# A change to a kernel

A Trainium2 kernel in raw Bass. Each change is traced through the code before it is run; then its result is given, and at the end why.

## The inputs

From the reference program:

~~~python
D_MODEL = 1024
BATCH = 1
SEQ = 512
DEPTH = 1
HG_HEADS = 8
HG_HEAD_DIM = 128
HG_WIDTH = HG_HEADS * HG_HEAD_DIM
HG_CHUNK = 64
LRU_WIDTH = D_MODEL
LRU_HEADS = 8
LRU_HEAD_DIM = LRU_WIDTH // LRU_HEADS
LRU_CONV = 4
LRU_C = 8.0
CONV_WIDTH = D_MODEL
CONV_KERNEL = 31
N_BRANCH = 3
D_FF = 2816
MIX_COLS = (4 * HG_WIDTH) + (2 * LRU_WIDTH) + (2 * CONV_WIDTH) + (N_BRANCH * D_MODEL)
_first_inputs = first_inputs
_narrow_inputs = first_inputs
GRID_W = 64
CTX_LEN = 256
A_HEADS = 8
A_HEAD_DIM = 64
D_A = A_HEADS * A_HEAD_DIM
LORA_W = 64
LORA_A = 64
LORA_G = 128
B_HEADS = 8
B_HEAD_DIM = 64
D_B = B_HEADS * B_HEAD_DIM
WIN_H = 8
WIN_W = 16
N_EXPERTS = 16
N_GROUPS = 4
EXPERTS_PER_GROUP = N_EXPERTS // N_GROUPS
TOP_K = 2
D_EXPERT = 512
RMS_EPS = 1e-6
GN_EPS = 64e-5
IN_SPLITS = (D_A, D_A, D_A, 2 * LORA_W, 2 * LORA_A, LORA_G, D_B, D_B, D_B, D_MODEL, D_MODEL)
IN_COLS = sum(IN_SPLITS)
IN_OFFSETS = tuple(int(o) for o in np.cumsum(IN_SPLITS)[:-1])
def setup_inputs(seed=0):
    out = dict(first_inputs(seed))
    for name, value in second_inputs(seed + 1).items():
        if name != "x":
            out[name + "_2"] = value
    return out
def setup_inputs(seed=0):
    import zlib
    import numpy as np
    out = dict(_drawn_inputs(seed))
    spreads = {}
    factors = {'cv_dw_b': 3.132,
     'cv_ln_g': 4.837,
     'cv_ln_b': 4.827,
     'ctx_2': 8.0,
     'c_ctx_2': 8.0,
     'mod_b_2': 8.0,
     'norm1_g_2': 8.0,
     'norm2_g_2': 37.686,
     'rw_w0_2': 43.512,
     'rw_w_lora_b_2': 64.0,
     'rw_a0_2': 64.0,
     'rw_a_lora_b_2': 64.0,
     'rw_k_k_2': 64.0,
     'rw_k_a_2': 64.0,
     'rw_r_k_2': 3.138,
     'rw_ln_g_2': 64.0,
     'rw_ln_b_2': 64.0,
     'na_q_g_2': 8.0,
     'na_k_g_2': 8.0,
     'na_rpb_2': 8.0,
     'proj_b_2': 7.306,
     'router_bias_2': 8.0}
    for name, (base, spread) in spreads.items():
        noise = np.random.default_rng([zlib.crc32(name.encode()), seed]).standard_normal(out[name].shape)
        drawn = base * np.exp(spread * noise) if base else spread * noise
        out[name] = jnp.asarray(drawn.astype(out[name].dtype))
    for name, factor in factors.items():
        out[name] = (out[name] * factor).astype(out[name].dtype)
    return out
~~~

## The kernel

This version passes the check below. Parts that the changes do not touch are left out, as marked.

~~~python
from contextlib import ExitStack
import numpy as np
import concourse.bass as bass
from concourse import mybir
ALU = mybir.AluOpType
ACT = mybir.ActivationFunctionType
AX = mybir.AxisListType
F32 = mybir.dt.float32
U32 = mybir.dt.uint32
F32R = mybir.dt.float32r
P = 128
T = 512
TC = 256
TA = T + TC
# ... lines 15 to 18 left out
HEADS = 8
SLAB = 8
RING = 4
# ... lines 22 to 49 left out
N_SLABS = _at
# ... lines 51 to 57 left out
    def __init__(self, sem, names, base=0):
        self.sem, self.names, self.base = sem, names.split(), base
        assert len(set(self.names)) == len(self.names)
    def at(self, unit, name):
        return unit * len(self.names) + (self.base + self.names.index(name) + 1)
# ... lines 63 to 66 left out
        self.sem = sem
        self.value = {mark: n + 1 for n, mark in enumerate(marks)}
        assert len(self.value) == len(marks)
    def at(self, name, unit):
        return self.value[name, unit]
    def end(self):
        return len(self.value)
def hybrid_block_kernel(nc, stream, par, x_t, mod_w, c_rows, vbias, gate_w, masks, ctx_t, rpb, router_w, lora, experts, spill, gates_dram, xs_dram, ys_dram, out):
    ctx = ExitStack()
    with ctx:
# ... lines 77 to 91 left out
        ones = sb("ones", [P, P])
# ... lines 93 to 119 left out
        psum = ctx.enter_context(nc.psum_tensor("psum", [P, 8, T], F32))
# ... lines 121 to 177 left out
        def keep_clock(pe, bank, n):
            for _ in range(n):
                pe.matmul(psum[:, bank, 0:P], ones[:, :], ones[:, :], start=True, stop=True, skip_group_check=True)
# ... lines 181 to 201 left out
        def start_pool(pool):
            pool.memset(ones[:, :], 1.0).then_inc(const_ready, 1)
# ... lines 204 to 236 left out
        def stream_sync(sp):
# ... lines 238 to 241 left out
            last = N_SLABS // RING * RING
# ... lines 243 to 538 left out
        def hgrn_values(pe, g):
            for s in range(4):
                w_high, w_low = use_split(pe, f"hv{g}", s)
                for c in range(4):
# ... lines 543 to 545 left out
                    for kk in range(2):
                        k = 2 * s + kk
                        cols = slice(4 * kk, 4 * kk + 4)
                        pe.matmul(psum[:, 4 + c, :], xh1[:, k, at], w_low[:, cols, :], start=k == 0, stop=False, skip_group_check=True)
                        pe.matmul(psum[:, 4 + c, :], xh1[:, k, at], w_high[:, cols, :], start=False, stop=False, skip_group_check=True)
                        ins = pe.matmul(psum[:, 4 + c, :], xn_r[:, k, at], w_high[:, cols, :], start=False, stop=k == DT - 1,
                                        skip_group_check=True)
# ... lines 553 to 572 left out
        def hgrn_intra(pe, h):
# ... lines 574 to 602 left out
            pe.matmul(psum[:, 5, :], ones[:, :], ho, start=True, stop=True).then_inc(hi.sem, 1)
# ... lines 604 to 618 left out
        def hgrn_act(act):
# ... lines 620 to 633 left out
            def softplus(h):
# ... lines 635 to 637 left out
                act.activation(hl1, he1, ACT.Ln, bias=ones[:, 0:1]).then_inc(s, 1)
            def forget(h, count):
                act.wait_ge(hv.sem, hv.at(h - 1, "t1"))
# ... lines 641 to 644 left out
                act.activation(he1, he1, ACT.Ln, bias=ones[:, 0:1], scale=lb[:, 0, h:h + 1]).then_inc(s, count)
            def head(h):
                last = h == HEADS - 1
# ... lines 648 to 659 left out
                act.activation(hkdT, psum[:, 4, :], ACT.Copy).then_inc(s, 3 if last else 1)
                if not last:
# ... lines 662 to 668 left out
                if not last:
# ... lines 670 to 672 left out
                act.activation(ho, psum[:, 4, :], ACT.Square).then_inc(s, 7 if last else 1)
                if not last:
# ... lines 675 to 695 left out
        def hgrn_dve(dve):
# ... lines 697 to 713 left out
            def forget(h, count):
# ... lines 715 to 720 left out
                own("t1")
# ... lines 722 to 732 left out
            def head(h):
                last = h == HEADS - 1
# ... lines 735 to 776 left out
                scores(7, 11 if last else 1)
                if not last:
# ... lines 779 to 863 left out
        def lru_pe(pe):
            pe.sem_inc(lp.sem, lp.base)
            keep_clock(pe, 7, 28)
# ... lines 867 to 870 left out
        def ln_mean_pe(pe):
            keep_clock(pe, 7, 13)
            for j in range(DT):
                pe.wait_ge(late, DT * (LATE - 1) + j + 1)
                ins = pe.matmul(psum[:, 6, :], ones[:, :], y_cv[:, j, :], start=j == 0, stop=j == DT - 1)
            ins.then_inc(ln_pe.sem, 1)
        def ln_var_pe(pe):
            keep_clock(pe, 7, 22)
            for j in range(DT):
                pe.wait_ge(ln_act.sem, ln_act.at(0, f"q{j}"))
                ins = pe.matmul(psum[:, 7, :], ones[:, :], lnsq[:, j, :], start=j == 0, stop=j == DT - 1)
            ins.then_inc(ln_pe.sem, 1)
        def lru_act(act):
# ... lines 884 to 886 left out
            def channels(j, last):
                b = lambda n: pv[:, bass.ds(j + (PAR_AT["b_mix"] + n * DT), 1)]
                done = lambda n: act.wait_ge(slab_used, j * 4 + (SLAB_AT["lru"] + n))
                ahead = (lambda n: split_hi(act, "merge", n)) if last else (lambda n: split_hi(act, "lru", 4 + n, j, 4))
# ... lines 891 to 944 left out
        def lru_dve(dve):
# ... lines 946 to 950 left out
            def channels(j, last):
                own = lambda name: dve.wait_ge(s, lv.at(j, name))
                tap = lambda name, t: pv[:, bass.ds(j + (PAR_AT[name] + t * DT), 1)]
                ahead = (lambda n: split_lo(dve, "merge", n)) if last else (lambda n: split_lo(dve, "lru", 4 + n, j, 4))
# ... lines 955 to 1029 left out
        def merge_pe(pe):
            for n in range(STEPS):
# ... lines 1032 to 1035 left out
                elif n == 0:
                    pe.wait_ge(la.sem, la.at(DT - 1, "lg"))
                elif n == 1:
# ... lines 1039 to 1057 left out
            for m in range(DT):
                pe.wait_ge(resid_ready, DT + m - 1)
                w = use_split(pe, "mix_out", m)
                if m == 0:
                    keep_clock(pe, 6, 12)
# ... lines 1063 to 1071 left out
        def merge_act(act):
            def next_slab(j):
                if j < 2 * STEPS:
                    split_hi(act, "merge", j)
                elif j < 2 * STEPS + 4:
# ... lines 1077 to 1142 left out
        Z = mem[:, 0:23 * TA].rearrange("p (n t) -> p n t", t=TA)
# ... lines 1144 to 1170 left out
        def mod_and_norms_pe(pe):
            keep_clock(pe, 2, 12)
            norm_pe(pe, 4)
            keep_clock(pe, 2, 6)
            for j in range(DT):
                pe.wait_ge(cn_act.sem, cn_act.at(0, f"q{j}"))
                ins = pe.matmul(psum[:, 5, 0:TC], ones[:, :], sqc[:, j, :], start=j == 0, stop=j == DT - 1)
            ins.then_inc(cn_pe, 1)
            keep_clock(pe, 2, 18)
# ... lines 1180 to 1244 left out
        def qk_square(act, n):
# ... lines 1246 to 1250 left out
            if n < 4:
                src = Z[:, NORMED[n], 0:T]
            else:
                src = Z[:, NORMED[n], :]
# ... lines 1255 to 1263 left out
        def qk_norm(dve, n):
# ... lines 1265 to 1268 left out
            z = Z[:, NORMED[n], 0:T] if n < 4 else Z[:, NORMED[n], :]
            dve.scalar_tensor_tensor(z, z, col("q_g") if n < 4 else col("k_g"), rstd, ALU.mult, ALU.mult).then_inc(qk_dve.sem, 1)
        def block2_pe(pe):
            for t in range(23):
# ... lines 1273 to 1288 left out
                if t == 1:
                    keep_clock(pe, 2, 24)
# ... lines 1291 to 1294 left out
            for s in range(4):
                w_high, w_low = use_split(pe, "v2", s)
                for tt in range(6):
                    at = slice(tt % 4 * P, tt % 4 * P + P)
                    high, low = (xh2, xn_r) if tt < 4 else (hch, hcl)
                    for kk in range(2):
                        k = 2 * s + kk
                        cols = slice(4 * kk, 4 * kk + 4)
                        pe.matmul(psum[:, tt, :], high[:, k, at], w_low[:, cols, :], start=k == 0, stop=False, skip_group_check=True)
                        pe.matmul(psum[:, tt, :], high[:, k, at], w_high[:, cols, :], start=False, stop=False, skip_group_check=True)
                        ins = pe.matmul(psum[:, tt, :], low[:, k, at], w_high[:, cols, :], start=False, stop=k == DT - 1,
                                        skip_group_check=True)
# ... lines 1307 to 1311 left out
        def block2_act(act):
# ... lines 1313 to 1322 left out
            for t in range(23):
                act.wait_ge(slab_used, SLAB_AT["in2"] + t + 1)
                act.activation(Z[:, IN2[t], 0:T], psum[:, t % 2, :], ACT.Copy).then_inc(in2_act, 1)
# ... lines 1326 to 1344 left out
        def block2_dve(dve):
# ... lines 1346 to 1368 left out
            for t in range(23):
                if IN2[t] in BOTH:
                    u = t - 4
                    dve.wait_ge(slab_used, SLAB_AT["in2"] + t + 1)
                    dve.tensor_copy(Z[:, IN2[t], T:TA], psum[:, 2 + u % 2, 0:TC]).then_inc(in2_dve, 1)
# ... lines 1374 to 1437 left out
        def na_pe(pe):
            def scores(g):
# ... lines 1440 to 1448 left out
                q = [Z[r, 15 + p, qt * P:(qt + 1) * P] for r in of_head]
                for hh, r in enumerate(of_head):
                    pe.matmul(psum[:, hh, :], q[hh], Z[r, 19 + p, 0:T], start=True, stop=True)
                for hh, r in enumerate(of_head):
                    pe.matmul(psum[:, 2 + hh, 0:TC], q[hh], Z[r, 19 + p, T:TA], start=True, stop=True).then_inc(na_p.sem, 1)
# ... lines 1454 to 1462 left out
            def values(g):
# ... lines 1464 to 1468 left out
                for kt in range(6):
                    for hh in range(2):
                        first = pair(g) * P + 64 * hh
                        ins = pe.matmul(psum[64 * hh:64 * hh + 64, 6, 0:P], vB[:, kt, first:first + 64], pT[:, hh, kt * P:(kt + 1) * P],
                                        start=kt == 0, stop=kt == 5, skip_group_check=True)
# ... lines 1474 to 1492 left out
        def na_act(act):
# ... lines 1494 to 1504 left out
            for g in range(UNITS):
# ... lines 1506 to 1511 left out
                elif g // 2 + 3 < GATES:
# ... lines 1513 to 1554 left out
        L = 64
# ... lines 1556 to 1563 left out
        both = lambda v: v.rearrange("p (d q t) -> p d q t", d=2, q=4)
        half = lambda v, d: bd(v[:, 4 * L * d:4 * L * (d + 1)])
        kap, rho = [take(W8, "b") for _ in range(3)], [take(W8, "b") for _ in range(3)]
        bt, kt = take(W8, "b"), take(W8, "b")
        AT = [take(W8, "a") for _ in range(2)]
        XX = [take(2 * W8, "a") for _ in range(2)]
        CT, R1, R2 = ([take(W8, "a") for _ in range(2)] for _ in range(3))
        kT, bT, vt = ([take(W8, "b") for _ in range(2)] for _ in range(3))
        st = [take(W8, "a") for _ in range(2)]
        Ym, Gs, Us = take(W8, "a"), take(W8, "a"), take(W8, "a")
# ... lines 1574 to 1586 left out
        plast = [take(8, "a") for _ in range(3)]
        wlo = [shared[:, 1408 + n * T:1408 + (n + 1) * T] for n in range(2)]
        wg = wlo[0].rearrange("p (a c) -> p a c", a=2)
        knt = mem[:, 15 * TA:15 * TA + 4 * TA].rearrange("p (q t) -> p q t", q=4)
        NCH = 12
        LV = range(1, 6)
        emits = lambda c: c >= 4
        first_sum = lambda c: 4 <= c < 8
        second_sum = lambda c: c >= 8
# ... lines 1596 to 1602 stand in the diff
                self.sem = sem(name)
                self.value = {}
                for c in range(NCH):
                    for n in names(c):
                        self.value[c, n] = len(self.value) + 1
            def at(self, c, n):
                return self.value[c, n]
            def end(self):
                return len(self.value)
# ... lines 1612 to 1618 stand in the diff
        act_s = Marks("rwkv_act_state", lambda c: ("G", "U") + (("y0", "y1") if first_sum(c) else ()))
        dve_p = Marks("rwkv_dve_decay", lambda c: "t0 t1 cs0 ka0 cs1 ka1 kd0 bt0 kd1 bt1 pl0 pl1".split())
        dve_m = Marks("rwkv_dve_pairs", lambda c: ("XT", "X", "CT", "R1", "R2") if emits(c) else ("XT", "X", "CT"))
        dve_l = Marks("rwkv_dve_levels", lambda c: [f"{n}{l}{d}" for l in LV for n in ("ym", "x") + (("t",) if l < 5 else ()) for d in range(2)])
        dve_s = Marks("rwkv_dve_state", lambda c: (("z", "zz") if c + 1 < NCH else ()) + (("y0", "y1") if second_sum(c) else ()))
        pool_p = Marks("rwkv_pool_decay", lambda c: (("tb0", "ex0", "tb1", "ex1") if c else ("ex0", "ex1", "tb0", "tb1")) + ("kap0", "kap1") + (("rho0", "rho1") if emits(c) else ())
# ... lines 1625 to 1631 left out
        def first_token(c, d):
            if emits(c):
                return (c - 4) * L if d == 0 else T - L - (c - 4) * L
            return T + c * L if d == 0 else TA - L - c * L
        def seq(base, c, d):
            o = first_token(c, d)
            src = kkn if base is None else Z[:, base:base + 4, :]
# ... lines 1639 to 1642 left out
        def rwkv_pool(pool):
# ... lines 1644 to 1646 left out
            pool.memset(st[0], 0.0).then_inc(filled, 1)
# ... lines 1648 to 1654 left out
            for c in range(NCH):
                for d in range(2):
                    if c:
                        pool.wait_ge(act_p.sem, act_p.at(c, f"sg{d}"))
                        pool.wait_ge(dve_p.sem, dve_p.at(c - 1, f"bt{d}"))
                        pool.tensor_tensor(half(tb, d), seq(None, c, d), bd(sgb[d][:, 4 * L:8 * L]), ALU.mult).then_inc(pool_p.sem, 1)
                    pool.wait_ge(dve_p.sem, dve_p.at(c, f"cs{d}"))
# ... lines 1662 to 1668 left out
                for d in range(2):
                    pool.wait_ge(act_p.sem, act_p.at(c, f"pe{d}"))
                    if c >= 3 and d == 0:
                        pool.wait_ge(pe_s.sem, pe_s.at(c - 3, "y" if emits(c - 3) else "Z"))
                    pool.tensor_tensor(half(kap[c % 3], d), seq(None, c, d), half(pexc, d), ALU.mult).then_inc(pool_p.sem, 1)
                if emits(c):
                    for d in range(2):
                        pool.tensor_tensor(half(rho[c % 3], d), seq(0, c, d), half(pinc, d), ALU.mult).then_inc(pool_p.sem, 1)
                for d in range(2):
                    pool.wait_ge(dve_p.sem, dve_p.at(c, f"kd{d}"))
                    if c and d == 0:
                        pool.wait_ge(pe_m.sem, pe_m.at(c - 1, "R1" if emits(c - 1) else "kT"))
                    pool.tensor_tensor(half(kt, d), half(tk, d), half(pinv, d), ALU.mult).then_inc(pool_p.sem, 1)
            rwkv_out_pool(pool)
        def lora_in_act(act, c):
            if c:
                act.wait_ge(pe_w.sem, pe_w.at(c - 1, "w1"))
            for d in range(2):
                o = first_token(c, d)
                rows = slice(64 * d, 64 * d + 64)
                ins = act.activation(lw_c[rows, 0:L], Z[rows, 12, o:o + L], ACT.Tanh)
            ins.then_inc(act_w.sem, 1)
        def rwkv_act(act):
            s = kn_act.sem
            def sigmoid_in(c, d):
                act.wait_ge(dve_p.sem, dve_p.at(c, f"t{d}"))
# ... lines 1695 to 1697 left out
            def decays(c, d):
                act.wait_ge(dve_p.sem, dve_p.at(c, f"cs{d}"))
                if c:
                    act.wait_ge(dve_p.sem, dve_p.at(c - 1, f"pl{d}"))
# ... lines 1702 to 1706 left out
            def state_copy(c, name, bank, dst):
                act.wait_ge(pe_s.sem, pe_s.at(c, name))
                act.activation(dst, psum[:, bank(c), :], ACT.Copy).then_inc(act_s.sem, 1)
            def y_copy(c):
                if first_sum(c):
                    act.wait_ge(pe_s.sem, pe_s.at(c, "y"))
                    for d in range(2):
                        act.activation(y_chunk(c, d), half(psum[:, 7, :], d), ACT.Copy).then_inc(act_s.sem, 1)
            def unit(c):
                if c >= 2:
                    act.wait_ge(pe_s.sem, pe_s.at(c - 2, "U"))
                eye = two_ident.unsqueeze(1).unsqueeze(1).to_broadcast([P, 2, 4, L])
                act.activation(XX[c % 2].rearrange("p (d w q t) -> p d w q t", d=2, w=2, q=4)[:, :, 1, :, :], eye, ACT.Copy).then_inc(act_m.sem, 1)
            def pair_copy(c, name, dst):
                act.wait_ge(pe_m.sem, pe_m.at(c, name))
                act.activation(dst[c % 2], psum[:, M_BANK[name], :], ACT.Copy).then_inc(act_m.sem, 1)
            lora_in_act(act, 0)
# ... lines 1724 to 1737 left out
            lora_in_act(act, 1)
# ... lines 1739 to 1741 left out
            pair_copy(0, "kT", kT)
            pair_copy(0, "bT", bT)
            sigmoid_in(1, 0)
            sigmoid_in(1, 1)
            decays(1, 0)
            decays(1, 1)
            lora_in_act(act, 2)
            for c in range(NCH):
                more, next_too = c + 1 < NCH, c + 2 < NCH
                if c:
# ... lines 1752 to 1758 stand in the diff
                if next_too:
                    sigmoid_in(c + 2, 0)
                    sigmoid_in(c + 2, 1)
                    decays(c + 2, 0)
                if more:
                    pair_copy(c + 1, "kT", kT)
                if c:
                    y_copy(c - 1)
                if more:
# ... lines 1768 to 1778 stand in the diff
            ROWS = (slice(0, 64), slice(64, 128))
            tile_ = lambda v, n: v[:, n * L:(n + 1) * L]
            ACROSS, ALONG = 1, 0
            def tiles(n, bank, *terms, start=None, at=None, wide=L):
                first = n * L if at is None else at
                for i, (way, lhs, rhs) in enumerate(terms):
                    for h in range(2):
                        r, o = ROWS[h], ROWS[h ^ way]
                        ins = pe.matmul(psum[o, bank, first:first + wide], lhs(n)[r], rhs(n)[r],
                                        start=i == 0 if start is None else start, stop=i == len(terms) - 1, skip_group_check=True)
                return ins
            of = lambda v: lambda n: tile_(v, n)
            eye = lambda n: two_ident
            X_of = lambda c: lambda n: tile_(XX[c % 2], n + 4 * (n // 4))
            XT_of = lambda c: lambda n: tile_(XX[c % 2], n + 4 * (n // 4) + 4)
            ALL, LOW, HIGH = range(8), range(4), range(4, 8)
            turned_half = lambda tile, l, h: tile.rearrange("p (b h t) -> p b h t", h=2, t=2 ** l)[:, :, h, :]
            def beside(first, ones, first_done, second, twos, second_done=None):
                for i in range(max(len(ones), len(twos))):
                    if i < len(ones):
                        one = first(ones[i])
                    if i < len(twos):
                        two = second(twos[i])
                one.then_inc(first_done.sem, 1)
                if second_done is not None:
                    two.then_inc(second_done.sem, 1)
            def alone(first, ones, done):
# ... lines 1806 to 1819 stand in the diff
                            r = ROWS[d]
                            src = lw_c[r, 0:L] if m == 0 else Z[r, 13, o:o + L]
                            ins = pe.matmul(psum[:, 2 + d, (4 * m + q) * L:(4 * m + q + 1) * L], wlo[m][r, q * P:(q + 1) * P], src,
                                            start=True, stop=True)
                            if m == 1 and q == 3:
                                ins.then_inc(pe_w.sem, 1)
            def pair_AT(c):
                for d in range(2):
                    W(dve_p, c, f"bt{d}")
                W(pool_p, c, "kap1")
                if c:
                    W(dve_m, c - 1, "R2") if emits(c - 1) else W(act_m, c - 1, "kT")
                return lambda n: tiles(n, M_BANK["AT"], (ACROSS, of(bt), of(kap[c % 3])))
            def pair_CT(c):
                W(pool_p, c, "kt1")
                if c:
                    W(act_m, c - 1, "vt")
                return lambda n: tiles(n, M_BANK["CT"], (ACROSS, of(kt), of(kap[c % 3])))
            def pair_kT(c):
# ... lines 1839 to 1846 stand in the diff
                W(dve_m, c, "CT")
                return lambda n: tiles(n, M_BANK["R1"], (ACROSS, of(kt), of(rho[c % 3])))
            def pair_R2(c):
                W(act_m, c, "kT")
                return lambda n: tiles(n, M_BANK["R2"], (ACROSS, of(bt), of(rho[c % 3])))
            def pair_vt(c):
                W(dve_m, c, "R1" if emits(c) else "CT")
                v = lambda n: Z[:, 8 + n % 4, first_token(c, n // 4):first_token(c, n // 4) + L]
                return lambda n: tiles(n, M_BANK["vt"], (ACROSS, v, eye))
            def level_Y(c, l, d):
                if l == 1:
                    W(act_m, c, "AT")
                    W(dve_m, c, "X")
# ... lines 1860 to 1864 left out
                return lambda n: tiles(n, d, (ALONG, of(AT[c % 2]), changed), at=n % 4 * 32, wide=32)
            def level_W(c, l, d):
                W(dve_l, c, f"ym{l}{d}")
                last_rows = lambda n: turned_half(XT_of(c)(n), l, 1 - d)
                product = lambda n: Yc[:, n * 32:(n + 1) * 32]
                def one(n):
                    if l == 5:
                        return tiles(4 * d + n, d, (ALONG, of(Ym), last_rows), at=n * 32, wide=32)
                    return tiles(4 * d + n, d, (ALONG, XT_of(c), product), at=n * 32, wide=32)
                return one
            def state_G_old(c):
                if c:
                    W(dve_s, c - 1, "zz")
                if c < LAST_C and emits(c - 1):
                    W(act_s if first_sum(c - 1) else dve_s, c - 1, "y1")
                if c == LAST_C:
                    W(dve_m, c, "R2")
                return lambda n: tiles(n, G_BANK(c), (ACROSS, of(kap[c % 3]), of(st[c % 2])), start=n == 0)
            def state_G_new(c):
                W(act_m, c, "vt")
                W(dve_m, c, "CT")
                W(pe_s, c, "Gs")
                return lambda n: tiles(n, G_BANK(c), (ALONG, of(CT[c % 2]), of(vt[c % 2])), start=False)
            def state_U(c):
# ... lines 1889 to 1915 stand in the diff
            def level_Ys(c, l, other=None, done=None):
                for d in range(2):
                    y = level_Y(c, l, d)
                    if other is None:
                        alone(y, (LOW, HIGH)[d], pe_l)
                    else:
                        beside(y, (LOW, HIGH)[d], pe_l, other, (LOW, HIGH)[d], done if d else None)
# ... lines 1923 to 1926 left out
            lora_pe(0)
            for t in range(4):
                pe.wait_ge(kn_act.sem, kn_act.at(0, f"s{t}"))
                if KN_BANK[t] == 2:
                    W(dve_p, 0, "t1")
# ... lines 1932 to 1934 left out
            keep_clock(pe, 0, 48)
            pe.wait_ge(filled, FILLS["reset"])
            pe.wait_ge(kn_dve.sem, kn_dve.end(1))
            alone(pair_AT(0), ALL, pe_m)
            alone(pair_CT(0), ALL, pe_m)
            lora_pe(1)
            alone(pair_kT(0), ALL, pe_m)
            alone(pair_bT(0), ALL, pe_m)
            for c in range(NCH):
# ... lines 1944 to 1961 stand in the diff
                if more:
                    a = pair_AT(n)
                    beside(w, LOW, pe_l, a, LOW)
                    w = level_W(c, 2, 1)
                    beside(w, LOW, pe_l, a, HIGH, pe_m)
                    level_Ys(c, 3, pair_CT(n), pe_m)
                else:
                    alone(w, LOW, pe_l)
# ... lines 1970 to 1975 stand in the diff
                    beside(w, LOW, pe_l, z, LOW)
                    w = level_W(c, 3, 1)
                    beside(w, LOW, pe_l, z, HIGH, pe_s)
                else:
                    alone(w, LOW, pe_l)
                    alone(level_W(c, 3, 1), LOW, pe_l)
                if more:
                    level_Ys(c, 4, pair_kT(n), pe_m)
# ... lines 1984 to 2000 stand in the diff
                    level_Ys(c, 5)
                if r:
                    other = pair_R2(n)
                    w = level_W(c, 5, 0)
                    beside(w, LOW, pe_l, other, LOW)
                    w = level_W(c, 5, 1)
                    beside(w, LOW, pe_l, other, HIGH, pe_m)
                elif more:
                    alone(level_W(c, 5, 0), LOW, pe_l)
                    alone(level_W(c, 5, 1), LOW, pe_l)
                else:
                    w = level_W(c, 5, 0)
# ... lines 2013 to 2023 stand in the diff
            out_gate_pe(pe, 0)
            out_gate_pe(pe, 1)
            rwkv_out_pe(pe)
        def rwkv_dve(dve):
            s = kn_dve.sem
            W = lambda n: dve.wait_ge(s, kn_dve.at(0, n))
# ... lines 2030 to 2040 left out
            def logits(c, d):
                wait(pe_w, c, f"w{d}")
                if c:
                    wait(pool_p, c - 1, f"ex{d}")
                    wait(dve_p, c - 1, f"ka{d}")
                dve.tensor_tensor(sgb[d].rearrange("p (n t) -> p n t", n=8), psum[:, 2 + d, :].rearrange("p (n t) -> p n t", n=8),
                                  wab[:, d, :].unsqueeze(2).to_broadcast([P, 8, L]), ALU.add).then_inc(dve_p.sem, 1)
            def cumulate(c, d):
# ... lines 2049 to 2053 left out
                if d:
                    dve.tensor_tensor_scan(cs[:, ::-1], reset, sw[:, ::-1], 0.0, ALU.mult, ALU.add).then_inc(dve_p.sem, 1)
                else:
                    dve.tensor_tensor_scan(cs, reset, sw, 0.0, ALU.mult, ALU.add).then_inc(dve_p.sem, 1)
            def key_mix(c, d):
                if c:
                    wait(pool_p, c - 1, f"kt{d}")
                dve.scalar_tensor_tensor(half(tk, d), a_of(d), -1.0, col("k_a", 0, 4).unsqueeze(2).to_broadcast([P, 4, L]),
                                         ALU.add, ALU.mult).then_inc(dve_p.sem, 1)
            def key_out(c, d):
                wait(dve_p, c, f"ka{d}")
                dve.scalar_tensor_tensor(half(tk, d), half(tk, d), 1.0, seq(4, c, d), ALU.add, ALU.mult).then_inc(dve_p.sem, 1)
            def scaled_b(c, d):
                wait(pool_p, c, f"tb{d}")
                wait(act_p, c, f"pv{d}")
                if c and d == 0:
                    wait(pe_m, c - 1, "R2" if emits(c - 1) else "bT")
                dve.scalar_tensor_tensor(half(bt, d), half(tb, d), -1.0, half(pinv, d), ALU.mult, ALU.mult).then_inc(dve_p.sem, 1)
            def last_decay(c, d):
                wait(act_p, c, f"pi{d}")
                dve.tensor_copy(plast[c % 3][:, 4 * d:4 * d + 4], half(pinc, d)[:, :, (L - 1) * (1 - d)]).then_inc(dve_p.sem, 1)
            def chosen(c, w, bank, n):
                dve.memset(tick[:, :], 0.0)
                dve.copy_predicated(xx(c)[:, :, w, :, :], m8(n, U32), P8(bank)).then_inc(dve_m.sem, 1)
            def pair_XT(c):
                wait(act_m, c, "AT")
                chosen(c, 1, M_BANK["AT"], M_UP0)
            def pair_X(c):
                wait(dve_m, c, "XT")
                dve.transpose(xx(c)[:, :, 0, :, :], xx(c)[:, :, 1, :, :]).then_inc(dve_m.sem, 1)
            def masked(c, name, dst, n):
                wait(pe_m, c, name)
                dve.tensor_tensor(both(dst[c % 2]), P8(M_BANK[name]), m8(n), ALU.mult).then_inc(dve_m.sem, 1)
            blocks = lambda v, l, h: v.rearrange("p q (b h t) -> p q b h t", h=2, t=2 ** l)[:, :, :, h, :]
            packed = lambda v, l: v.rearrange("p (q b t) -> p q b t", q=4, t=2 ** l)
            def level_y(c, l):
                for d in range(2):
                    wait(pe_l, c, f"Y{l}{d}")
# ... lines 2092 to 2095 left out
            def level_x(c, l):
                for d in range(2):
                    wait(pe_l, c, f"W{l}{d}")
                    wait(dve_m, c, "X") if l == 1 else wait(dve_l, c, f"t{l - 1}{d}")
                    whole = xx(c)[:, d, 1 if l == 5 else 0, :, :]
                    then = blocks(whole, l, 1 - d if l == 5 else d)
                    dve.tensor_tensor(then, then, packed(psum[:, d, 0:2 * L], l), ALU.add).then_inc(dve_l.sem, 1)
                if l < 5:
                    for d in range(2):
                        wait(dve_l, c, f"x{l}{d}")
                        dve.transpose(xx(c)[:, d, 1, :, :], xx(c)[:, d, 0, :, :]).then_inc(dve_l.sem, 1)
            def state_add(c):
# ... lines 2108 to 2114 stand in the diff
                then = st[(c + 1) % 2].rearrange("p (n v) -> p n v", n=8)
                dve.tensor_tensor(then, then, plast[c % 3].unsqueeze(2).to_broadcast([P, 8, L]), ALU.mult).then_inc(dve_s.sem, 1)
            def y_sum(c):
                if second_sum(c):
                    wait(pe_s, c, "y")
                    for d in range(2):
                        wait(act_s, 11 - c + 4, f"y{1 - d}")
                        dve.tensor_tensor(y_chunk(c, d), y_chunk(c, d), half(psum[:, Y_BANK(c), :], d), ALU.add).then_inc(dve_s.sem, 1)
# ... lines 2123 to 2128 left out
            for t in range(4):
                dve.tensor_scalar(kkn[:, t, :], Z[:, 4 + t, :], col("k_k", t), None, ALU.mult).then_inc(s, 1)
# ... lines 2131 to 2160 left out
            for c in range(NCH):
                n, s = c + 1, c - 1
                more, next_too = n < NCH, c + 2 < NCH
                level_y(c, 1)
                if more:
# ... lines 2166 to 2170 left out
                if more:
# ... lines 2172 to 2179 left out
                if not more:
# ... lines 2181 to 2183 left out
                if not more:
                    bonus_pair_dve(dve, 3)
                if more:
# ... lines 2187 to 2190 left out
                if more:
# ... lines 2192 to 2195 left out
                if not more:
                    bonus_dve(dve, 0)
                if more:
# ... lines 2199 to 2209 left out
                if not more:
                    bonus_dve(dve, 1)
                if more and emits(n):
                    masked(n, "R1", R1, M_R)
                level_x(c, 5)
                if more and emits(n):
                    masked(n, "R2", R2, M_R)
# ... lines 2217 to 2219 left out
            y_sum(NCH - 1)
            rwkv_out_dve(dve)
        sgl = res_f[:, 0:T]
        gat = res_f[:, T:5 * T].rearrange("p (q t) -> p q t", q=4)
        rk = [sgb[0], sgb[1], csb, pinc]
        bon = [bt, kt, kap[0], rho[0]]
        ya = mem[:, 15 * TA:15 * TA + 4 * T].rearrange("p (q t) -> p q t", q=4)
# ... lines 2227 to 2233 stand in the diff
        xd = Steps(sem("rwkv_out_dve"), "p0 p1 p2 p3 b0 b1 b2 b3 sum_m mu_m cen_m sum_o mu_o cen_o var is sa sb f0 f1 f2 f3")
        xe = Steps(sem("rwkv_out_pe"), "b0 b1 b2 b3 g2 g3 g0 g1 t0 t1 t2 t3")
        gate_a = part_of_mem("gate_a", 57 * T, [DT, T], F32)
        ye = Steps(sem("rwkv_ya"), "y")
        merged2 = mem[:, 12 * T:20 * T].rearrange("p (m t) -> p m t", t=T)
        gs = mem[:, DT * T:DT * T + 2 * T].rearrange("p (b t) -> p b t", b=2)
# ... lines 2240 to 2249 left out
        m2x_act = Steps(sem("merge2_x_hi"), "b0 b1 b2 b3 a0 a1 a2 a3")
        m2x_pool = Steps(sem("merge2_x_lo"), "b0 b1 b2 b3")
# ... lines 2252 to 2255 left out
            else:
                eng.wait_ge(slab_used, SLAB_AT["proj"] + 4 * half + m // 2 + 1)
        def proj_product(pe, half, m, bank, high, low):
            w = use_split(pe, "proj", 4 * half + m // 2)
            for k in range(4):
                ins = product(pe, psum[:, bank, :], w, 4 * (m % 2) + k, high[:, k, :], low[:, k, :], k == 0, k == 3)
# ... lines 2262 to 2269 stand in the diff
                pe.wait_ge(xa.sem, xa.at(0, "sgl"))
                pe.wait_ge(lora_in, 48)
            if q >= 2:
                pe.wait_ge(dve_l.sem, dve_l.at(LAST_C, f"x5{q - 2}"))
            else:
                pe.wait_ge(xd.sem, xd.at(0, f"b{q + 2}"))
            pe.matmul(psum[:, GATE_BANK[q], :], wg[:, q // 2, q % 2 * P:(q % 2 + 1) * P], sgl, start=True, stop=True).then_inc(xe.sem, 1)
        def rwkv_out_pe(pe):
            def attention_half(m):
                if m == 0:
                    pe.wait_ge(m2x_pool.sem, m2x_pool.end(1))
                    pe.wait_ge(dve_s.sem, dve_s.at(LAST_C - 1, "y1"))
                elif m == 1:
                    pe.wait_ge(act_s.sem, act_s.at(LAST_C, "G"))
                elif m == 2:
                    pe.wait_ge(act_s.sem, act_s.at(LAST_C, "U"))
                elif m == 3:
                    pe.wait_ge(dve_s.sem, dve_s.end())
# ... lines 2288 to 2293 left out
            pe.wait_ge(xd.sem, xd.at(0, "sb"))
            for q in range(4):
                for c in range(8):
                    for h in range(2):
                        r, o = slice(64 * h, 64 * h + 64), slice(64 - 64 * h, 128 - 64 * h)
                        ins = pe.matmul(psum[o, q, c * L:(c + 1) * L], yacc[r, c, q, :], two_ident[r, :], start=True, stop=True,
                                        skip_group_check=True)
# ... lines 2301 to 2303 left out
        def rwkv_before_out_act(act):
            s = xa.sem
            act.wait_ge(pool_p.sem, pool_p.end())
            act.wait_ge(dve_p.sem, dve_p.end())
            act.wait_ge(pe_w.sem, pe_w.end())
            act.activation(sgl, Z[:, 14, 0:T], ACT.Sigmoid).then_inc(s, 1)
            for q in range(4):
                act.activation(ybh[:, q, :], yb[:, q, :], ACT.Copy).then_inc(m2x_act.sem, 1)
            act.wait_ge(xd.sem, xd.at(0, "p3"))
            for j in range(4):
                split_hi(act, "proj", j)
        def rwkv_out_act(act):
            s = xa.sem
            for q in range(4):
                act.wait_ge(xd.sem, xd.at(0, f"b{q}"))
# ... lines 2319 to 2322 left out
            for part, n in ((MIDDLE, "m"), (OUTER, "o")):
                act.wait_ge(xd.sem, xd.at(0, f"cen_{n}"))
                act.activation(ysq[:, part], yacc[:, part], ACT.Square).then_inc(s, 1)
            act.wait_ge(xd.sem, xd.at(0, "var"))
# ... lines 2327 to 2329 left out
        def bonus_pair_dve(dve, q):
# ... lines 2331 to 2333 left out
            dve.scalar_tensor_tensor(rk[q], Z[:, q, 0:T], col("r_k", q), Z[:, 4 + q, 0:T], ALU.mult, ALU.mult).then_inc(xd.sem, 1)
        def bonus_dve(dve, q):
            dve.wait_ge(xe.sem, xe.at(0, f"b{q}"))
            dve.tensor_tensor(bon[q], psum[:, BONUS_BANK[q], :], Z[:, 8 + q, 0:T], ALU.mult).then_inc(xd.sem, 1)
        def centred_dve(dve, part, n):
            s = xd.sem
            shape = [P, len(range(8)[part]), 4, L]
            dve.tensor_reduce(gst[:, 0, part], yacc[:, part], AX.X, ALU.add).then_inc(s, 1)
            dve.wait_ge(s, xd.at(0, f"sum_{n}"))
            dve.tensor_scalar(gst[:, 0, part], gst[:, 0, part], 1.0 / L, None, ALU.mult).then_inc(s, 1)
            dve.wait_ge(s, xd.at(0, f"mu_{n}"))
            dve.tensor_tensor(yacc[:, part], yacc[:, part], gst[:, 0, part].unsqueeze(3).to_broadcast(shape), ALU.subtract).then_inc(s, 1)
        def rwkv_before_out_dve(dve):
            bonus_dve(dve, 2)
            bonus_dve(dve, 3)
            dve.wait_ge(dve_s.sem, dve_s.at(LAST_C - 1, "y1"))
            centred_dve(dve, MIDDLE, "m")
        def rwkv_out_dve(dve):
            s = xd.sem
            own = lambda n: dve.wait_ge(s, xd.at(0, n))
# ... lines 2354 to 2358 left out
            dve.wait_ge(dve_s.sem, dve_s.end())
# ... lines 2360 to 2386 left out
        def merge2_pool(pool):
# ... lines 2388 to 2392 left out
            pool.wait_ge(dve_s.sem, dve_s.end())
# ... lines 2394 to 2622 left out
        def three(pe, bank, x_hi_, x_lo_, w, cols, start, stop):
            hi_, lo_ = w
            pe.matmul(bank, x_hi_, lo_[:, cols], start=start, stop=False, skip_group_check=True)
            pe.matmul(bank, x_hi_, hi_[:, cols], start=False, stop=False, skip_group_check=True)
            return pe.matmul(bank, x_lo_, hi_[:, cols], start=False, stop=stop, skip_group_check=True)
# ... lines 2628 to 2637 left out
        def moe_pe(pe):
            pe.wait_ge(router_in, 16)
            keep_clock(pe, 1, 14)
# ... lines 2641 to 2656 left out
            keep_clock(pe, 1, 15)
            pe.wait_ge(rs.sem, rs.at(0, "chosen"))
            pe.wait_ge(filled, FILLS["tri"])
            pe.matmul(psum[:, 1, 0:64], tri, picked, start=True, stop=False, skip_group_check=True)
            for t in range(1, 4):
                pe.matmul(psum[:, 1, t * E:64], ones[:, :], picked[:, 0:64 - t * E], start=False, stop=t == 3, skip_group_check=True)
            for t in range(4):
                ins = pe.matmul(psum[:, 6, 0:E], ones[:, :], picked[:, t * E:(t + 1) * E], start=t == 0, stop=t == 3)
            ins.then_inc(rank_pe, 1)
            pe.wait_ge(xt_ready, 8)
            keep_clock(pe, 3, 80)
# ... lines 2668 to 2700 left out
            for t in range(4):
                if t == 0:
                    keep_clock(pe, 0, 50)
# ... lines 2704 to 2762 left out
        def router_dve(dve):
# ... lines 2764 to 2842 left out
            dve.tensor_tensor_scan(cum, ones[:, 0:E], over, 0.0, ALU.mult, ALU.add).then_inc(s, 1)
# ... lines 2844 to 2924 left out
        def _(sp):
# ... lines 2926 to 2929 left out
        def _(pool):
# ... lines 2931 to 2937 left out
        def _(act):
# ... lines 2939 to 2951 left out
        def _(pe):
# ... lines 2953 to 2961 left out
        def _(dve):
# ... lines 2963 to 3018 left out
def lay_out(inputs):
    i = {k: np.asarray(v) for k, v in inputs.items()}
    parts = []
    def ffn(w_in, w_out):
        s = k_slabs(w_in)
        parts.append(s.reshape(2, FT, P, SLAB, P).transpose(1, 0, 2, 3, 4).reshape(2 * FT, P, SLAB, P))
        parts.append(w_out.reshape(FT, P, SLAB, P))
# ... lines 3026 to 3029 left out
    parts.extend([heads[0:3], values[0], values[1], heads[3:]])
    parts.append(mix[[4, 5, 6, 7]].transpose(1, 0, 2, 3, 4).reshape(-1, P, SLAB, P))
    branch = np.stack([k_slabs(i["w_branch"][0, b]) for b in range(3)])
    parts.append(np.stack([mix[8:11], branch], axis=2).reshape(-1, P, SLAB, P))
    parts.append(k_slabs(i["w_out_mix"][0]))
    ffn(i["ffn2_w_in"][0], i["ffn2_w_out"][0])
    in2 = i["w_in_2"][0]
    parts.append(k_slabs(in2[:, 0:2944])[[15, 16, 17, 18, 19, 20, 21, 22, *range(4, 14), 0, 1, 2, 3, 14]])
    parts.append(in2[:, 2944:3456].reshape(4, 2, P, 4, P).transpose(0, 2, 1, 3, 4).reshape(4, P, SLAB, P))
    gates = k_slabs(in2[:, 3456:5504]).reshape(2, DT, P, SLAB, P)
    proj = np.concatenate([i["proj_a_2"][0], i["proj_b_2"][0]])
    parts.append(gates.transpose(1, 0, 2, 3, 4).reshape(-1, P, SLAB, P))
    parts.append(k_slabs(proj).reshape(4, 2, P, 2, 4, P).transpose(3, 0, 2, 1, 4, 5)[::-1].reshape(-1, P, SLAB, P))
    parts.append(k_slabs(i["w_out_2"][0]))
    stream = np.concatenate(parts)
# ... lines 3045 to 3090 left out
~~~

## The check

Each version is built for the chip and then run in the instruction-level simulator with its race detector on. The run must end, and the outputs must be finite and agree with the reference within bounds. A version can fail by a data race, a semaphore race, a deadlock, NaN or inf, wrong values, a read of memory that it has not written, or a refusal by the build. The simulator fills memory that was never written with NaN and refuses most reads of bytes that still belong to an earlier tile.

## Change 1, to the kernel above

~~~diff
--- before.py
+++ after.py
@@ -1596,7 +1596,7 @@
         M_BANK = dict(vt=6, AT=4, CT=6, kT=4, bT=5, R1=6, R2=4)
         LAST_C = NCH - 1
         G_BANK = lambda c: 4 if c == LAST_C else 7
-        U_BANK = lambda c: 5 if c == LAST_C else 7
+        U_BANK, Z_BANK = 5, 2
         Y_BANK = lambda c: 6 if c == LAST_C else 7
         class Marks:
             def __init__(self, name, names):
@@ -1612,7 +1612,8 @@
         pe_w = Marks("rwkv_pe_lora", lambda c: ("w0", "w1"))
         pe_m = Marks("rwkv_pe_pairs", lambda c: ("AT", "CT", "kT", "bT") + (("R1", "R2") if emits(c) else ()) + ("vt",))
         pe_l = Marks("rwkv_pe_levels", lambda c: [f"{n}{l}{d}" for l in LV for n in "YW" for d in range(2)])
-        pe_s = Marks("rwkv_pe_state", lambda c: ("Gs", "ys", "G", "yv", "U", "y") if c == LAST_C else ("Gs", "G", "U", "Z") + (("ys", "y") if emits(c) else ()))
+        pe_s = Marks("rwkv_pe_state", lambda c: ("Gs", "ys", "G", "yv", "U", "y") if c == LAST_C else
+                     ("Gs", "G", "ys", "U", "yv", "Zv", "Z", "y") if emits(c) else ("Gs", "G", "U", "Zv", "Z"))
         act_w = Marks("rwkv_act_lora", lambda c: ("lw",))
         act_p = Marks("rwkv_act_decay", lambda c: ("th0", "sg0", "th1", "sg1", "pi0", "pv0", "pe0", "pi1", "pv1", "pe1"))
         act_m = Marks("rwkv_act_pairs", lambda c: ("I", "AT", "kT", "bT", "vt"))
@@ -1752,7 +1753,9 @@
                     state_copy(c - 1, "G", G_BANK, Gs)
                 pair_copy(c, "vt", vt)
                 if c:
-                    state_copy(c - 1, "U", U_BANK, Us)
+                    state_copy(c - 1, "U", lambda c: U_BANK, Us)
+                if c + 3 < NCH:
+                    lora_in_act(act, c + 3)
                 if more:
                     unit(c + 1)
                     pair_copy(c + 1, "AT", AT)
@@ -1768,11 +1771,9 @@
                     pair_copy(c + 1, "bT", bT)
                 if next_too:
                     decays(c + 2, 1)
-                if c + 3 < NCH:
-                    lora_in_act(act, c + 3)
             rwkv_before_out_act(act)
             state_copy(LAST_C, "G", G_BANK, Gs)
-            state_copy(LAST_C, "U", U_BANK, Us)
+            state_copy(LAST_C, "U", lambda c: U_BANK, Us)
             rwkv_out_act(act)
         def rwkv_pe(pe):
             W = lambda marks, c, name: pe.wait_ge(marks.sem, marks.at(c, name))
@@ -1806,14 +1807,16 @@
                 for n in ones:
                     one = first(n)
                 one.then_inc(done.sem, 1)
-            def lora_pe(c):
+            def lora_pe(c, parts=(0, 1)):
                 for d in range(2):
                     if c:
                         W(dve_p, c - 1, f"t{d}")
+                if c >= 4:
+                    W(dve_s, c - 4, "z")
                 if c == 2:
                     keep_clock(pe, 2, 20)
                 W(act_w, c, "lw")
-                for m in range(2):
+                for m in parts:
                     for q in range(4):
                         for d in range(2):
                             o = first_token(c, d)
@@ -1839,8 +1842,8 @@
                 W(dve_m, c, "XT")
                 return lambda n: tiles(n, M_BANK["kT"], (ACROSS, of(kt), eye))
             def pair_bT(c):
-                if c:
-                    W(act_m, c - 1, "bT")
+                if c >= 2:
+                    W(act_s, c - 2, "U")
                 return lambda n: tiles(n, M_BANK["bT"], (ACROSS, of(bt), eye))
             def pair_R1(c):
                 W(pool_p, c, "rho1")
@@ -1889,27 +1892,29 @@
                 W(dve_l, c, "x51")
                 W(act_s, c, "G")
                 if c == LAST_C:
-                    W(act_m, c, "bT")
-                return lambda n: tiles(n, U_BANK(c), (ALONG, XT_of(c), of(Gs)))
+                    W(xd, 0, "b1")
+                else:
+                    W(act_m, c + 1, "bT")
+                return lambda n: tiles(n, U_BANK, (ALONG, XT_of(c), of(Gs)))
+            def state_Z_values(c):
+                W(dve_p, min(c + 3, NCH - 1), "t1")
+                return lambda n: tiles(n, Z_BANK, (ACROSS, of(kT[c % 2]), of(vt[c % 2])), start=n == 0)
             def state_Z(c):
                 W(act_s, c, "U")
-                return lambda n: tiles(n, 7, (ACROSS, of(kT[c % 2]), of(vt[c % 2])), (ACROSS, of(bT[c % 2]), of(Us)))
+                W(pe_s, c, "Zv")
+                return lambda n: tiles(n, Z_BANK, (ACROSS, of(bT[c % 2]), of(Us)), start=False)
             def state_y_old(c):
                 if c < LAST_C:
-                    W(dve_s, c, "z")
+                    W(act_s, c, "G")
                 else:
                     W(dve_s, c - 1, "zz")
                     W(act_m, c, "vt")
                 return lambda n: tiles(n, Y_BANK(c), (ACROSS, of(rho[c % 3]), of(st[c % 2])), start=n == 0)
-            def state_y_new(c):
-                W(dve_m, c, "R2")
-                W(pe_s, c, "ys")
-                return lambda n: tiles(n, 7, (ALONG, of(R1[c % 2]), of(vt[c % 2])), (ALONG, of(R2[c % 2]), of(Us)), start=False)
-            def last_y_values(c):
+            def state_y_values(c):
                 W(dve_m, c, "R2")
                 W(pe_s, c, "ys")
                 return lambda n: tiles(n, Y_BANK(c), (ALONG, of(R1[c % 2]), of(vt[c % 2])), start=False)
-            def last_y_state(c):
+            def state_y(c):
                 W(act_s, c, "U")
                 W(pe_s, c, "yv")
                 return lambda n: tiles(n, Y_BANK(c), (ALONG, of(R2[c % 2]), of(Us)), start=False)
@@ -1944,18 +1949,18 @@
                 n, s = c + 1, c - 1
                 more, last, y, r = n < NCH, c > 0, emits(s), n < NCH and emits(n)
                 if last:
-                    W(dve_p, min(n, NCH - 1), "t1")
-                    keep_clock(pe, 2, 4)
                     level_Ys(c, 1, state_G_old(s), pe_s)
                     alone(state_G_new(s), ALL, pe_s)
                 else:
                     level_Ys(c, 1)
-                if c + 2 < NCH:
-                    lora_pe(c + 2)
+                    lora_pe(2)
                 v = pair_vt(c)
                 beside(level_W(c, 1, 0), LOW, pe_l, v, LOW)
                 beside(level_W(c, 1, 1), LOW, pe_l, v, HIGH, pe_m)
-                level_Ys(c, 2)
+                if y:
+                    level_Ys(c, 2, state_y_old(s), pe_s)
+                else:
+                    level_Ys(c, 2)
                 if last:
                     alone(state_U(s), ALL, pe_s)
                 w = level_W(c, 2, 0)
@@ -1970,6 +1975,10 @@
                     alone(level_W(c, 2, 1), LOW, pe_l)
                     bonus_pe(pe, 0)
                     level_Ys(c, 3)
+                if y:
+                    beside(state_y_values(s), ALL, pe_s, state_Z_values(s), ALL, pe_s)
+                elif last:
+                    alone(state_Z_values(s), ALL, pe_s)
                 w = level_W(c, 3, 0)
                 if last:
                     z = state_Z(s)
@@ -1984,17 +1993,19 @@
                 else:
                     bonus_pe(pe, 1)
                     level_Ys(c, 4)
+                if y:
+                    alone(state_y(s), ALL, pe_s)
                 w = level_W(c, 4, 0)
-                if y:
-                    beside(w, LOW, pe_l, state_y_old(s), ALL, pe_s)
-                    alone(state_y_new(s), ALL, pe_s)
+                if more:
+                    b = pair_bT(n)
+                    beside(w, LOW, pe_l, b, LOW)
+                    w = level_W(c, 4, 1)
+                    beside(w, LOW, pe_l, b, HIGH, pe_m)
                 else:
                     alone(w, LOW, pe_l)
-                w = level_W(c, 4, 1)
-                if more:
-                    beside(w, LOW, pe_l, pair_bT(n), ALL, pe_m)
-                else:
-                    alone(w, LOW, pe_l)
+                    alone(level_W(c, 4, 1), LOW, pe_l)
+                if c + 3 < NCH:
+                    lora_pe(c + 3, (0,))
                 if r:
                     level_Ys(c, 5, pair_R1(n), pe_m)
                 else:
@@ -2013,11 +2024,13 @@
                     beside(w, LOW, pe_l, state_G_old(c), ALL, pe_s)
                     w = level_W(c, 5, 1)
                     beside(w, LOW, pe_l, state_y_old(c), ALL, pe_s)
+                if c + 3 < NCH:
+                    lora_pe(c + 3, (1,))
             alone(state_G_new(LAST_C), ALL, pe_s)
-            alone(last_y_values(LAST_C), ALL, pe_s)
+            alone(state_y_values(LAST_C), ALL, pe_s)
             alone(state_U(LAST_C), ALL, pe_s)
             bonus_pe(pe, 2)
-            alone(last_y_state(LAST_C), ALL, pe_s)
+            alone(state_y(LAST_C), ALL, pe_s)
             bonus_pe(pe, 3)
             out_gate_pe(pe, 2)
             out_gate_pe(pe, 3)
@@ -2108,7 +2121,7 @@
                 wait(pe_s, c, "Z")
                 if emits(c - 1):
                     wait(pe_s, c - 1, "y")
-                dve.tensor_tensor(st[(c + 1) % 2], st[c % 2], psum[:, 7, :], ALU.add).then_inc(dve_s.sem, 1)
+                dve.tensor_tensor(st[(c + 1) % 2], st[c % 2], psum[:, Z_BANK, :], ALU.add).then_inc(dve_s.sem, 1)
             def state_decay(c):
                 wait(dve_s, c, "z")
                 wait(dve_p, c, "pl1")
@@ -2227,7 +2240,7 @@
         ysq = mem[:, 15 * TA + 4 * T:15 * TA + 8 * T].rearrange("p (c q v) -> p c q v", c=8, q=4)
         gst = mem[:, 15 * TA + 8 * T:15 * TA + 8 * T + P].rearrange("p (s c q) -> p s c q", s=4, c=8)
         MIDDLE, OUTER = slice(1, 7), slice(0, 8, 7)
-        BONUS_BANK = (2, 3, 2, 3)
+        BONUS_BANK = (3, 5, 2, 3)
         GATE_BANK = (2, 3, 0, 1)
         PROJ_B_BANK = (7, 4, 5, 6, 7, 4, 5, 6)
         xa = Steps(sem("rwkv_out_act"), "sgl n0 n1 n2 n3 g2 g3 g0 g1 sqm sqo std")
@@ -2262,8 +2275,12 @@
             ins.then_inc(slab_used if m % 2 else proj_even, 1)
         def bonus_pe(pe, q):
             pe.wait_ge(xd.sem, xd.at(0, f"p{q}"))
-            if q >= 2:
-                pe.wait_ge(xd.sem, xd.at(0, f"b{q - 2}"))
+            if q == 1:
+                pe.wait_ge(act_s.sem, act_s.at(LAST_C - 1, "U"))
+            if q == 2:
+                pe.wait_ge(dve_s.sem, dve_s.at(LAST_C - 1, "z"))
+            if q == 3:
+                pe.wait_ge(xd.sem, xd.at(0, "b0"))
             pe.matmul(psum[:, BONUS_BANK[q], :], same_head, rk[q], start=True, stop=True).then_inc(xe.sem, 1)
         def out_gate_pe(pe, q):
             if q == 2:
~~~

### Trace

1. Hunks in order.
 - `U_BANK, Z_BANK = 5, 2`: U moves from PSUM bank 7 to 5 for every chunk but the last, which was in 5 already, Z from 7 to 2.
 - `pe_s` gets a new mark order, with `Zv`.
 - ACT: `lora_in_act(c + 3)` moves up, directly behind the U copy. Both U copies use `lambda c: U_BANK`.
 - `lora_pe` takes `parts` and a wait on `dve_s z` for c >= 4. It writes banks 2 and 3.
 - `pair_bT` waits on `act_s U` of c-2 instead of `act_m bT` of c-1 (bank 5).
 - `state_U`, `state_Z_values`, `state_Z`, `state_y_old`, `state_y_values` and `state_y` change waits and banks.
 - PE loop: lora is issued one iteration earlier and split; ys, yv, Zv and y move; the t1 wait and `keep_clock(pe, 2, 4)` go; bT is split LOW/HIGH.
 - The tail uses the renamed functions.
 - DVE `state_add` reads bank 2.
 - `BONUS_BANK = (3, 5, 2, 3)`, with new waits in `bonus_pe`.

2. Mark order against issue order. Iteration c, s = c-1, 4 <= s <= 10: `level_Ys(c, 1, state_G_old(s), pe_s)` gives Gs and `alone(state_G_new(s))` gives G. `level_Ys(c, 2, state_y_old(s), pe_s)` gives ys, then U. `beside(state_y_values(s), ALL, pe_s, state_Z_values(s), ALL, pe_s)` gives yv then Zv, then Z, then y. This equals the tuple. For s <= 3 the order is Gs, G, U, Zv, Z, also equal. Chunk 11 issues Gs, ys, G, yv, U, y after y of 10: equal. For `pe_m`, bT(n) increments at the second W4 beside, after kT(n) and before R1(n): equal.

3. Lora order. Iteration 0 issues `lora_pe(2)` (it sits inside the `else`), then both parts of 3. Iteration 1 issues 4, and iteration 8 issues 11. Only `m == 1 and q == 3` increments, so `pe_w` keeps w0, w1 per chunk. Between parts (0,) and (1,) PE issues Ys5/W5 on banks 0 and 1, R1 on 6 and R2 on 4, so banks 2 and 3 are untouched. Each lora tile is a single start/stop product, so a cleared written-bit harms no earlier tile.

4. Is `lw_c` overwritten too early? ACT in iteration c waits `pe_w.at(c + 2, "w1")`, and both parts of lora(c+2) precede w1 on PE. The Trainium skill's TensorE page says MATMULs start and complete in program order, so all reads are over. For c = 0 the wait is for lora(2), issued before `pair_vt(0)`; its own `lw` was produced before the ACT loop. For c = 5, lora(7) was issued in iteration 4. No cycle arises.

5. Bank 2: lora against Z. `state_Z_values(s)` waits `dve_p` t1 of min(s+3, 11) = c+2. Iteration 1: lora(3) has been issued and t1 of 3 follows DVE's `logits(3, 1)`, after `logits(3, 0)` read bank 2. Iteration 5 waits for chunk 7, the latest lora issued. Iterations 9, 10 and 11 wait for chunk 11. In the other direction, lora(c+3) waits `dve_s z` of c-1. Iteration 1: lora(4) waits z of 0, the DVE read of bank 2. Iteration 0 has no Z. Z against the previous Z: `state_G_old(s)` waits zz of s-1, which follows that z. Both directions are ordered.

6. Does Z accumulate properly? `start=n == 0` fires for both h, clearing the two 64-partition halves of bank 2; tiles 1..7 then overwrite where bits are clear. `state_Z` adds with `start=False` after waiting Zv. The written-bits fit the PSUM page's rule of one `first_mm` for a shared bank. Within a tile, h=0 and h=1 write different quadrants.

7. Bank 5: bT against U. U(s) waits `act_m.at(s + 1, "bT")`, the ACT read of bT(c), done in ACT's iteration c-1. bT(n) waits `act_s` U of n-2 = s. What about bT(1), now with no wait of its own? `pair_CT(1)` earlier in iteration 0 waits `act_m` vt of 0, a higher value than bT of 0 in the mark order. That closes it, and the same line covers later chunks.

8. Bank 7: G, then y. `state_y_old(s)` waits `act_s` G, so the G read is over. The next G_old waits y1 when s emits. Without y (s <= 3), is G(s) read before G_old(s+1)? PE already waited `act_s` G in `state_U(s)`. For s = 10, `attention_half(0)` waits y1 of 10 before using bank 7.

9. SBUF reuse with the earlier reads. `kT[s%2]` and `bT[s%2]` are overwritten by copies for chunk c+1, which wait on `pe_m` kT and bT marks issued after Zv and Z. R1 and R2 of n are masked after their `pe_m` marks, later than yv and y of s. `Us` is rewritten only after the next U product, behind y. `st[s%2]` is rewritten by `state_add(s+1)`, which waits y of s when it emits. `kap` and `rho` reuse waits y of c-3 when it emits, else Z, still the final mark.

10. New cycles? `state_y_old` and `state_U` need ACT's G copy and the previous iteration's bT copy; both are ahead of ACT's U copy. ACT's `y_copy(c - 1)` sits between kT(c+1) and bT(c+1); PE issues y between Ys4 with kT and W4 with bT. lora(c+3) waits z of s after W4; the old `state_y_old` waited z before W4 for emitting s, so that z precedes DVE's `level_x(c, 4)` there.

11. The least certain one: PE now waits t1 of c+2 before W3. If DVE does `logits(c + 2, 1)` after `level_x(c, 3)`, PE and DVE block each other. Those DVE lines (2166 to 2195) are left out. The printed ACT order places `sigmoid_in(c + 2, ·)` after the AT(c+1) copy and before kT(c+1). PE issues AT during W2 and kT with Ys4, so a placement around level 2 is natural but not shown. No printed line makes the cycle. The logits' own waits (pool ex and ka of c+1, w of c+2) need nothing later on PE.

12. Bonus banks in iteration 11. q=0 uses bank 3, last read by t1 of 11, already awaited in iteration 9. q=1 uses bank 5 after `act_s` U of 10; then U(11) waits `xd` b1, and DVE runs `bonus_dve(dve, 1)` before `level_x(c, 5)`. PE issued `bonus_pe(pe, 1)` before Ys4, so no cycle. q=2 uses bank 2 after z of 10. q=3 uses bank 3 after b0. The gates on banks 2 and 3 wait b2 and b3. `attention_half(2)` on bank 5 waits `act_s` U of 11. `W(xd, 0, "b1")` resolves through `Steps.at(0, "b1")`, and `xd` exists by the time the closure runs.

13. Removed lines. The deleted t1 wait protected bank 2 from the deleted `keep_clock(pe, 2, 4)`; lora itself still waits t of its predecessor. `keep_clock(pe, 2, 20)` in `lora_pe(2)` runs after t of 1 and before any Z.

14. Weighing: every reuse of banks 2, 5 and 7 has an ordering wait, and mark orders match issue orders. The riskiest new access is Z in bank 2, closed by `W(dve_p, min(c + 3, NCH - 1), "t1")` one way and `W(dve_s, c - 4, "z")` the other. What remains is a deadlock through the unseen DVE placement of the logits. The forecast is a pass.

Verdict before the run: it passes the check (chance of passing: 84 in 100).

### Result

The version passed the check. It also gave the right result on a Trainium2 chip.

## Why change 1 passed

A near version failed with a data race:

~~~text
PsumBankConflict: PSUM bank conflict (core 0): DVE READ(psum) and the earlier PE WRITE(psum) both use PSUM bank 1, partitions 0-31, and nothing orders them: the earlier instruction is PE instruction #9011 and engine DVE is only synchronized with PE instructions through #9000.
Prior Instruction I-11975 :  PE Matmult out=[dt.float32@psum_set+896:[[4096, 128], [1, 128]]] in=[dt.float32@ones_set:[[128, 128], [1, 128]], dt.float32@ones_set:[[128, 128], [1, 128]]] start_tensor_calc=True stop_tensor_calc=True tile_size=(128, 128) tile_position=(0, 0) 
[cut]
~~~

From that version to this one:

~~~diff
--- before.py
+++ after.py
@@ -1950,6 +1950,4 @@
                 more, last, y, r = n < NCH, c > 0, emits(s), n < NCH and emits(n)
                 if last:
-                    for _ in range(4):
-                        pe.matmul(psum[:, 1, 3 * P:T], ones[:, :], ones[:, :], start=True, stop=True, skip_group_check=True)
                     level_Ys(c, 1, state_G_old(s), pe_s)
                     alone(state_G_new(s), ALL, pe_s)
~~~

The rule comes from the message and the Trainium skill's PSUM page: two engines must be ordered per bank and quadrant, whatever columns they use. The change deletes `W(dve_p, min(n, NCH - 1), "t1")` and `keep_clock(pe, 2, 4)` together.

The near version put four unguarded clock matmuls at that place, into `psum[:, 1, 3 * P:T]`. Offset 896 in the message is 512 + 384, so bank 1, columns 384 to 511. The DVE read is likely `level_x` of the previous chunk at level 5, which takes `psum[:, d, 0:2 * L]` with d = 1: columns 0 to 127 of the same bank. Nothing makes PE wait for that read there. The message names the bank, the partitions and the PE matmul, but not which DVE instruction reads.

Here those matmuls are gone, and the first PE work of an iteration is `level_Ys(c, 1, ...)`, whose level 1 waits include `W(dve_m, c, "X")`. What orders the write of bank 1 behind the old level 5 read lies partly in lines 1860 to 1864, left out.

The moved work holds by printed lines. In bank 2, `state_Z_values` waits t1 of min(c + 3, 11), and `W(dve_s, c - 4, "z")` guards the next lora. In bank 5, `W(act_m, c + 1, "bT")` and `W(act_s, c - 2, "U")` alternate U and bT. The message says nothing about these.

The trace in hindsight. The forecast was right. Steps 5 and 7 decided it: the two-way waits in bank 2 and in bank 5.

Step 11 rested on a guess about the left-out DVE lines 2166 to 2195; the result settles that PE and DVE do not block each other there. Step 13 checked the deleted t1 wait for bank 2 only. It did not ask whether that wait also held PE back from banks 0 and 1 at the start of an iteration, which is the region where the near version failed. The result settles that doubt for this version in the simulator; the right result on the chip agrees.

To carry over. When a change deletes or moves clock-keeping matmuls together with their wait, check the bank each remaining or replacement matmul writes against the last DVE read of that bank in the previous iteration, even where the columns are disjoint.
